# GLA intra-chunk scores and output regrouped from two heads per step to four heads per 128-token tile, with a small spacer tile in the constant pool

A Trainium2 kernel in Tile, reviewed for correctness before it was run.

## The reference

~~~python
import math
import jax, jax.numpy as jnp
from jax import lax
import numpy as np
D_MODEL = 1024
BATCH = 1
SEQ = 1024
DEPTH = 1
CHUNK = 64
Q_BLOCK = 128
EPS = 1e-6
D_MIX = D_MODEL
CONV_W = D_MIX // 4
CONV_K = 3
DIFF_HEADS = 4
DIFF_DH = D_MIX // 16
DIFF_DV = 2 * DIFF_DH
DIFF_W = DIFF_HEADS * DIFF_DV
GLA_HEADS = 4
GLA_DK = D_MIX // 16
GLA_DV = D_MIX // 16
GLA_W = GLA_HEADS * GLA_DV
GLA_RANK = 16
GLA_TAU = 16.0
D_FF = 4 * D_MODEL
SIZES = (CONV_W, CONV_W, CONV_W,
         DIFF_HEADS * 2 * DIFF_DH, DIFF_HEADS * 2 * DIFF_DH, DIFF_W,
         GLA_HEADS * GLA_DK, GLA_HEADS * GLA_DK, GLA_W, GLA_W, GLA_RANK)
D_IN = sum(SIZES)
SPLITS = tuple(int(s) for s in np.cumsum(SIZES)[:-1])
kernel_name = 'hybrid_conv_diffattn_gla_block'
def rms_norm(x, g):
    xf = x.astype(jnp.float32)
    y = xf * lax.rsqrt(jnp.mean(jnp.square(xf), axis=-1, keepdims=True) + EPS)
    return (y * g.astype(jnp.float32)).astype(x.dtype)
def short_conv(u, b_gate, c_gate, w):
    z = c_gate * u
    y = lax.conv_general_dilated(z, w.astype(z.dtype)[:, None, :], window_strides=(1,),
                                 padding=[(CONV_K - 1, 0)],
                                 dimension_numbers=('NWC', 'WIO', 'NWC'),
                                 feature_group_count=CONV_W)
    return b_gate * y
def diff_attention(q, k, v, q_g, k_g, lam, sub_g, lam_init):
    bsz, seq = q.shape[0], q.shape[1]
    q = rms_norm(q, q_g).astype(jnp.float32) * (DIFF_DH ** -0.5)
    k = rms_norm(k, k_g).astype(jnp.float32)
    v = v.astype(jnp.float32)
    nb = seq // Q_BLOCK
    qb = jnp.moveaxis(q.reshape(bsz, nb, Q_BLOCK, DIFF_HEADS, 2, DIFF_DH), 1, 0)
    pos = jnp.arange(seq)
    key_chunk = pos // CHUNK
    slopes = jnp.asarray([2.0 ** (-8.0 * (h + 1) / DIFF_HEADS) for h in range(DIFF_HEADS)],
                         dtype=jnp.float32)
    def block(args):
        q_blk, i = args
        tq = i * Q_BLOCK + jnp.arange(Q_BLOCK)
        dist = jnp.abs(tq[:, None] - pos[None, :]).astype(jnp.float32)
        visible = key_chunk[None, :] <= (tq // CHUNK)[:, None]
        bias = jnp.where(visible[None], -slopes[:, None, None] * dist[None], -jnp.inf)
        s = jnp.einsum('bqhcd,bkhcd->bchqk', q_blk, k) + bias
        p = jax.nn.softmax(s, axis=-1)
        a = p[:, 0] - lam * p[:, 1]
        return jnp.einsum('bhqk,bkhe->bqhe', a, v)
    o = lax.map(block, (qb, jnp.arange(nb)))
    o = jnp.moveaxis(o, 0, 1).reshape(bsz, seq, DIFF_HEADS, DIFF_DV)
    return rms_norm(o, sub_g) * (1.0 - lam_init)
def gla(q, k, v, g_out, a_lr, a_w, a_b, norm_g):
    bsz, seq = q.shape[0], q.shape[1]
    nc = seq // CHUNK
    shp_k = (bsz, nc, CHUNK, GLA_HEADS, GLA_DK)
    log_a = jax.nn.log_sigmoid((a_lr @ a_w + a_b).astype(jnp.float32)) / GLA_TAU
    b = jnp.cumsum(log_a.reshape(shp_k), axis=2)
    b_last = b[:, :, -1]
    qf = q.astype(jnp.float32).reshape(shp_k) * (GLA_DK ** -0.5)
    kf = k.astype(jnp.float32).reshape(shp_k)
    vf = v.astype(jnp.float32).reshape(bsz, nc, CHUNK, GLA_HEADS, GLA_DV)
    q_in = qf * jnp.exp(b)
    k_in = kf * jnp.exp(-b)
    k_end = kf * jnp.exp(b_last[:, :, None] - b)
    causal = jnp.tril(jnp.ones((CHUNK, CHUNK), dtype=bool))
    att = jnp.where(causal, jnp.einsum('bcthd,bcshd->bchts', q_in, k_in), 0.0)
    o_intra = jnp.einsum('bchts,bcshe->bcthe', att, vf)
    kv = jnp.einsum('bcshd,bcshe->bchde', k_end, vf)
    def step(state, inp):
        dec, kv_c = inp
        return dec[..., None] * state + kv_c, state
    s0 = jnp.zeros((bsz, GLA_HEADS, GLA_DK, GLA_DV), jnp.float32)
    _, s_prev = lax.scan(step, s0, (jnp.moveaxis(jnp.exp(b_last), 1, 0), jnp.moveaxis(kv, 1, 0)))
    o_inter = jnp.einsum('bcthd,bchde->bcthe', q_in, jnp.moveaxis(s_prev, 0, 1))
    o = (o_intra + o_inter).reshape(bsz, seq, GLA_HEADS, GLA_DV)
    o = rms_norm(o, norm_g).reshape(bsz, seq, GLA_W)
    return o * jax.nn.silu(g_out.astype(jnp.float32))
def setup_inputs(seed: int = 0) -> dict:
    key = jax.random.key(seed)
    ks = jax.random.split(key, 15)
    def nrm(k, shape, scale):
        return jax.random.normal(k, shape, jnp.float32) * scale
    return {
        'x': nrm(ks[0], (BATCH, SEQ, D_MODEL), 1.0),
        'ln1_g': 1.0 + nrm(ks[1], (DEPTH, D_MODEL), 0.02),
        'w_in': nrm(ks[2], (DEPTH, D_MODEL, D_IN), D_MODEL ** -0.5),
        'conv_w': nrm(ks[3], (DEPTH, CONV_K, CONV_W), CONV_K ** -0.5),
        'q_norm_g': 1.0 + nrm(ks[4], (DEPTH, DIFF_DH), 0.02),
        'k_norm_g': 1.0 + nrm(ks[5], (DEPTH, DIFF_DH), 0.02),
        'diff_lambda': nrm(ks[6], (DEPTH, 4, DIFF_DH), 0.1),
        'diff_subln_g': 1.0 + nrm(ks[7], (DEPTH, DIFF_DV), 0.02),
        'gla_alpha_w': nrm(ks[8], (DEPTH, GLA_RANK, GLA_HEADS * GLA_DK), GLA_RANK ** -0.5),
        'gla_alpha_b': nrm(ks[9], (DEPTH, GLA_HEADS * GLA_DK), 0.01),
        'gla_norm_g': 1.0 + nrm(ks[10], (DEPTH, GLA_DV), 0.02),
        'w_out': nrm(ks[11], (DEPTH, D_MIX, D_MODEL), D_MIX ** -0.5),
        'ln2_g': 1.0 + nrm(ks[12], (DEPTH, D_MODEL), 0.02),
        'w_mlp1': nrm(ks[13], (DEPTH, D_MODEL, D_FF), D_MODEL ** -0.5),
        'w_mlp2': nrm(ks[14], (DEPTH, D_FF, D_MODEL), D_FF ** -0.5),
    }
def reference(x, ln1_g, w_in, conv_w, q_norm_g, k_norm_g, diff_lambda, diff_subln_g,
              gla_alpha_w, gla_alpha_b, gla_norm_g, w_out, ln2_g, w_mlp1, w_mlp2):
    bsz, seq = x.shape[0], x.shape[1]
    for l in range(DEPTH):
        h = rms_norm(x, ln1_g[l])
        z = h @ w_in[l]
        (u, c_b, c_c, d_q, d_k, d_v, g_q, g_k, g_v, g_g, g_a) = jnp.split(z, SPLITS, axis=-1)
        y_conv = short_conv(u, c_b, c_c, conv_w[l])
        lam_init = 0.8 - 0.6 * math.exp(-0.3 * l)
        lp = diff_lambda[l].astype(jnp.float32)
        lam = jnp.exp(jnp.sum(lp[0] * lp[1])) - jnp.exp(jnp.sum(lp[2] * lp[3])) + lam_init
        y_diff = diff_attention(d_q.reshape(bsz, seq, DIFF_HEADS, 2, DIFF_DH),
                                d_k.reshape(bsz, seq, DIFF_HEADS, 2, DIFF_DH),
                                d_v.reshape(bsz, seq, DIFF_HEADS, DIFF_DV),
                                q_norm_g[l], k_norm_g[l], lam, diff_subln_g[l], lam_init)
        y_gla = gla(g_q, g_k, g_v, g_g, g_a, gla_alpha_w[l], gla_alpha_b[l], gla_norm_g[l])
        y = jnp.concatenate([y_conv.astype(x.dtype),
                             y_diff.reshape(bsz, seq, DIFF_W).astype(x.dtype),
                             y_gla.astype(x.dtype)], axis=-1)
        x = x + y @ w_out[l]
        h2 = rms_norm(x, ln2_g[l])
        x = x + jnp.square(jax.nn.relu(h2 @ w_mlp1[l])) @ w_mlp2[l]
    return x
_drawn_inputs = setup_inputs
def setup_inputs(seed=0):
    import zlib
    import numpy as np
    out = dict(_drawn_inputs(seed))
    spreads = {}
    factors = {'q_norm_g': 7.083,
     'k_norm_g': 6.072,
     'diff_subln_g': 5.63,
     'gla_alpha_b': 8.0,
     'gla_norm_g': 8.0,
     'ln2_g': 3.605}
    for name, (base, spread) in spreads.items():
        noise = np.random.default_rng([zlib.crc32(name.encode()), seed]).standard_normal(out[name].shape)
        drawn = base * np.exp(spread * noise) if base else spread * noise
        out[name] = __import__('jax').numpy.asarray(drawn.astype(out[name].dtype))
    for name, factor in factors.items():
        out[name] = (out[name] * factor).astype(out[name].dtype)
    return out
~~~

## The kernel before

This version passed the check below.

Parts that the change does not touch are left out, as marked.

~~~python
from contextlib import ExitStack
from itertools import chain
import concourse.bass as bass
import concourse.tile as tile
from concourse import mybir
from concourse._compat import with_exitstack
from concourse.masks import make_identity
F32 = mybir.dt.float32
F32R = mybir.dt.float32r
BF16 = mybir.dt.bfloat16
I32 = mybir.dt.int32
AF = mybir.ActivationFunctionType
ALU = mybir.AluOpType
AX = mybir.AxisListType
PSUM = bass.MemoryType.PSUM
DRAM = bass.MemoryType.DRAM
P = 128
T = 1024
D = 1024
NT = T // P
KC = D // P
DFF = 4096
EPS = 1e-6
HEADS = 4
LAM_INIT = 0.8 - 0.6
MASK_DIST = 3.0e37
C_U, C_B, C_C = 0, 256, 512
C_DQ, C_DK, C_DV = 768, 1280, 1792
C_GQ, C_GK, C_GV, C_GG, C_GA = 2304, 2560, 2816, 3072, 3328
@with_exitstack
def hybrid_block(ctx, tc, x, ln1_g, w_in, conv_w, q_norm_g, k_norm_g, diff_lambda, diff_subln_g,
                 gla_alpha_w, gla_alpha_b, gla_norm_g, w_out, ln2_g, w_mlp1, w_mlp2, out):
    nc = tc.nc
    x2, out2 = x[0], out[0]
    w_in, w_out, w_mlp1, w_mlp2 = w_in[0], w_out[0], w_mlp1[0], w_mlp2[0]
    const = ctx.enter_context(tc.tile_pool(name="const", bufs=1, side="left"))
    wpool = ctx.enter_context(tc.tile_pool(name="wpool", bufs=2, side="right"))
    act_cm = tc.tile_pool(name="act", bufs=4, side="left", reuse_waits="tile")
    actp = ctx.enter_context(act_cm)
    c1_cm = tc.tile_pool(name="c1", bufs=1, side="left", reuse_waits="tile")
    c1 = c1_cm.__enter__()
    stat_cm = tc.tile_pool(name="stat", bufs=2, side="left", reuse_waits="tile")
    stat = stat_cm.__enter__()
    cv_cm = tc.tile_pool(name="cv", bufs=3, side="left", reuse_waits="tile")
    cv = cv_cm.__enter__()
    psum = ctx.enter_context(tc.tile_pool(name="psum", bufs=1, space=PSUM))
    dram = ctx.enter_context(tc.tile_pool(name="dram", bufs=1, space=DRAM))
    def ps_mm():
        return psum.tile([P, 512], F32, name="ps_mm", tag="mm", bufs=3)
    def ps_s():
        return psum.tile([P, 512], F32, name="ps_s", tag="s", bufs=2)
    def ps_tr():
        return psum.tile([P, 512], F32, name="ps_tr", tag="tr", bufs=2)
    def ps_av():
        return psum.tile([P, 512], F32, name="ps_av", tag="av", bufs=1)
    def stage():
        return wpool.tile([P, 1024], F32, name="wst", tag="st", bufs=2)
    nc.scalar.preload_act_table_set("natural_log_exp_and_others")
    ident = const.tile([P, P], F32, name="ident")
    make_identity(nc, ident)
    def rstd_of(m, n, tag, stat=stat):
        ln = stat.tile([P, n], F32, name=f"ln_{tag}", tag=f"ln_{tag}")
        y = stat.tile([P, n], F32, name=f"y_{tag}", tag=f"y_{tag}")
        t = stat.tile([P, n], F32, name=f"t_{tag}", tag=f"t_{tag}")
        nc.scalar.activation(ln, m, AF.Ln)
        nc.scalar.activation(y, ln, AF.Exp, scale=-0.5)
        nc.vector.tensor_tensor(t, y, y, op=ALU.mult)
        nc.vector.tensor_tensor(t, t, m, op=ALU.mult)
        nc.vector.tensor_scalar(t, t, -0.5, 1.5, op0=ALU.mult, op1=ALU.add)
        nc.vector.tensor_tensor(y, y, t, op=ALU.mult)
        return y
    cum = c1.tile([P, P], F32, name="cum")
    nc.gpsimd.memset(cum, 1.0 / 16.0)
    nc.gpsimd.affine_select(cum, cum, pattern=[[1, P]], compare_op=ALU.is_ge, fill=0.0,
                            base=0, channel_multiplier=-1)
    nc.gpsimd.memset(cum[0:64, 64:128], 0.0)
    aw = c1.tile([17, 256], F32, name="aw")
    ydram = dram.tile([KC, P, T], F32, name="ydram")
    fdram = {i: dram.tile([DFF // 256, P, 512], F32, name=f"fdram{i}") for i in range(1, 8)}
    x1d = dram.tile([NT, P, D], F32, name="x1d")
    class BlockSums:
        def __init__(self, nm, w, step):
            r, c = w.shape[0] // 2, w.shape[1] // 2
            self.a = {11: w[0:r, 0:c], 21: w[0:r, c:2 * c], 12: w[r:2 * r, 0:c], 22: w[r:2 * r, c:2 * c]}
            self.s = {i: dram.tile([r, c], F32, name=f"{nm}{i}") for i in (5, 2, 4, 1)}
            self.rows = [slice(i, i + step) for i in range(0, r, step)]
        def steps(self):
            a, s = self.a, self.s
            for parts in (((s[5], a[21], a[22]), (s[2], a[12], a[22])), ((s[4], s[5], a[12]),), ((s[1], s[4], a[11]),)):
                for dst, src, _ in parts:
                    for o in self.rows:
                        yield nc.gpsimd.dma_start(dst[o, :], src[o, :])
                for dst, _, other in parts:
                    for o in self.rows:
                        yield nc.gpsimd.dma_start(dst[o, :], other[o, :], accum_op=ALU.add)
        def operand(self, i):
            return self.s[i] if i in self.s else self.a[{3: 11, 6: 21, 7: 12}[i]]
    sums1, sums2 = BlockSums("w1s", w_mlp1, 128), BlockSums("w2s", w_mlp2, 512)
    sum_steps = chain(sums1.steps(), sums2.steps())
    paced = const.tile([1, 1], F32, name="paced")
    def next_sum(when):
        g = nc.gpsimd.tensor_copy(paced, when)
        with tc.issue_after(g.ins):
            next(sum_steps)
    def split(hi, lo, src):
        nc.scalar.copy(hi, src)
        return nc.vector.tensor_tensor(lo, src, hi.bitcast(F32), op=ALU.subtract)
    def load_w(w, c0, ncol):
        wb = []
        for kh in range(2):
# ... lines 111 to 113 left out
            hi = wpool.tile([P, 4, 272], F32R, name="whi", tag="hi", bufs=4)
            lo = wpool.tile([P, 4, 272], F32R, name="wlo", tag="lo", bufs=4)
            split(hi[:, :, 0:256], lo[:, :, 0:256], st)
            if ncol > 256:
                sx = c1.tile([P, 4, ncol - 256], F32, name="sx", tag="sx", bufs=2)
# ... lines 119 to 122 left out
    def mm3(ps, lh, ll, rh, rl, first, last):
        nc.tensor.matmul(ps, lh, rl, start=first, stop=False)
        nc.tensor.matmul(ps, lh, rh, start=False, stop=False)
        return nc.tensor.matmul(ps, ll, rh, start=False, stop=last)
    def act_tiles(pool, nm):
        return [[(pool.tile([P, 4, 512], F32R, name=f"{nm}h", tag="ah"),
                  pool.tile([P, 4, 512], F32R, name=f"{nm}l", tag="al")) for kh in range(2)] for th in range(2)]
# ... lines 130 to 146 left out
    def norm_stats(ssq, nparts, stat):
        if nparts > 1:
            m0 = stat.tile([P, 1], F32, name="m0", tag="m0")
            nc.vector.tensor_reduce(m0, ssq, axis=AX.X, op=ALU.add)
        else:
            m0 = ssq
        m = stat.tile([P, 1], F32, name="mln", tag="mln")
        nc.vector.tensor_scalar(m, m0, 1.0 / D, EPS, op0=ALU.mult, op1=ALU.add)
        r = rstd_of(m, 1, "lnx", stat)
        return r
    def transposes(xn, act, tt, kh):
        th, o = tt // 4, (tt % 4) * P
        tp = ps_tr()
        for j in range(4):
            nc.tensor.transpose(tp[:, j * P:(j + 1) * P], xn[:, j * P:(j + 1) * P], ident)
        ah, al = act[th][kh]
        tv = tp.rearrange("p (c n) -> p c n", c=4)
        nc.scalar.copy(ah[:, :, o:o + P], tv)
        nc.vector.tensor_tensor(al[:, :, o:o + P], tv, ah[:, :, o:o + P].bitcast(F32), op=ALU.subtract)
    r1_cm = tc.tile_pool(name="r1", bufs=2, side="right", reuse_waits="tile")
    r1 = r1_cm.__enter__()
    gla_cm = tc.tile_pool(name="gla", bufs=1, side="right", reuse_waits="tile")
    gp = gla_cm.__enter__()
    def g4(nm):
        return gp.tile([P, 1024], F32, name=nm, tag="g4", bufs=8)
    def y_store(kc, th, yt):
        nc.scalar.dma_start(ydram[kc, :, th * 512:(th + 1) * 512], yt)
    def y_tile():
        return cv.tile([P, 512], F32, name="yt", tag="yt", bufs=2)
    def c4(nm):
        return cv.tile([P, T], F32, name=nm, tag="cz", bufs=3)
# ... lines 178 to 181 left out
    g1 = g4("g1")
    nc.sync.dma_start(g1, ln1_g[0:1, :].broadcast_to([P, D]))
    gate = [g4("gate") for _ in range(2)]
    alr = g4("alr")
    nc.gpsimd.memset(alr[0:17, :], 1.0)
    def x_tile(tt):
# ... lines 188 to 193 left out
        ssq = stat.tile([P, 2], F32, name="ssq1", tag="ssq1")
        xsq = gp.tile([P, D], BF16, name="tmp", tag="tmp", bufs=2)
        for i in range(np_):
            sl = slice(i * w, (i + 1) * w)
            nc.scalar.activation(xsq[:, sl], xt[:, sl], AF.Square, accum_out=ssq[:, i:i + 1])
        r = norm_stats(ssq[:, 0:np_], np_, stat)
        for i in range(np_):
            sl = slice(i * w, (i + 1) * w)
            nc.vector.scalar_tensor_tensor(xt[:, sl], xt[:, sl], r, g1[:, sl], op0=ALU.mult, op1=ALU.mult)
        for kh in range(2):
            transposes(xt[:, kh * 512:kh * 512 + 512], hT, tt, kh)
    def gate_tile(tt):
        i, th = tt % 4, tt // 4
        ps = gemm_b(wb, hT, tt, 272)
        a_t = gp.tile([P, 16], F32, name="a_t", tag="a_t", bufs=2)
        nc.scalar.copy(a_t, ps[:, 256:272])
        nc.scalar.copy(gate[th][:, i * 256:(i + 1) * 256], ps[:, 0:256])
        atp = ps_tr()
        nc.tensor.transpose(atp[0:16, 0:P], a_t, ident)
        nc.scalar.copy(alr[0:16, tt * P:(tt + 1) * P], atp[0:16, 0:P])
    wu = ps_av()
    for i in range(16):
        nc.tensor.transpose(wu[:, (i % 4) * P:(i % 4 + 1) * P], ident, ident)
    x_tile(0)
    wb = load_w(w_in, C_GG, 272)
    x_tile(1)
    for tt in range(NT):
        if tt + 2 < NT:
            x_tile(tt + 2)
        gate_tile(tt)
    nc.sync.dma_start(aw[0:16, :], gla_alpha_w[0])
    nc.sync.dma_start(aw[16:17, :], gla_alpha_b[0:1, :])
    rows = c1.tile([18, P], F32, name="rows")
    R_Q, R_K, R_SUB, R_GN, R_CW = 0, 1, 2, 3, 4
    for i in range(2):
        cs = slice(i * 64, (i + 1) * 64)
        nc.sync.dma_start(rows[R_Q:R_Q + 1, cs], q_norm_g[0:1, :])
        nc.sync.dma_start(rows[R_K:R_K + 1, cs], k_norm_g[0:1, :])
# ... lines 232 to 235 left out
    rows_ps = ps_tr()
    nc.tensor.transpose(rows_ps[:, 0:18], rows[0:18, :], ident[0:18, 0:18])
    g2c = const.tile([P, KC], F32, name="g2c")
    nc.vector.tensor_copy(g2c, rows_ps[:, 10:18])
    cols = c1.tile([P, 12], F32, name="cols")
    nc.vector.tensor_copy(cols[:, 0:10], rows_ps[:, 0:10])
    qg = c1.tile([P, 2], F32, name="qg")
# ... lines 243 to 246 left out
    lp = wpool.tile([1, 4, 64], F32, name="lp", tag="st")
    nc.sync.dma_start(lp, diff_lambda)
    lpp = wpool.tile([1, 2, 64], F32, name="lpp", tag="st")
    lpv = lp.rearrange("o (a b) d -> o a b d", b=2)
    nc.vector.tensor_tensor(lpp, lpv[:, :, 0, :], lpv[:, :, 1, :], op=ALU.mult)
    lsum = c1.tile([1, 4], F32, name="lsum")
    nc.vector.tensor_reduce(lsum[:, 0:2], lpp, axis=AX.X, op=ALU.add)
    e_base = c1.tile([1, 2], F32, name="e_base")
    nc.gpsimd.memset(e_base, 2.718281828459045)
    nc.gpsimd.tensor_tensor(lsum[:, 2:4], e_base, lsum[:, 0:2], op=ALU.pow)
    nlam1 = c1.tile([1, 2], F32, name="nlam1")
    nc.vector.tensor_tensor(nlam1[:, 0:1], lsum[:, 3:4], lsum[:, 2:3], op=ALU.subtract)
    nc.vector.tensor_scalar(nlam1[:, 1:2], nlam1[:, 0:1], -LAM_INIT, None, op0=ALU.add)
    ones1 = c1.tile([1, P], F32, name="ones1")
    nc.vector.memset(ones1, 1.0)
    nlam_ps = ps_tr()
    nc.tensor.matmul(nlam_ps[:, 0:1], ones1, nlam1[:, 1:2], start=True, stop=True)
    nlam = c1.tile([P, 1], F32, name="nlam")
    nc.vector.tensor_copy(nlam, nlam_ps[:, 0:1])
    la = [g4("la") for _ in range(2)]
    for j in range(4):
        ps = ps_s()
        for i in range(2):
            tt = 2 * j + i
            nc.tensor.matmul(ps[:, i * 256:(i + 1) * 256], alr[0:17, tt * P:(tt + 1) * P], aw,
                             start=True, stop=True)
        lv = la[j // 2][:, (j % 2) * 512:(j % 2) * 512 + 512]
        tmp = gp.tile([P, 512], F32, name="tmp", tag="tmp", bufs=2)
        nc.scalar.copy(lv, ps)
        nc.vector.scalar_tensor_tensor(tmp, lv, -1.0, lv, op0=ALU.mult, op1=ALU.min)
        nc.scalar.activation(tmp, tmp, AF.Exp)
        nc.scalar.activation(tmp, tmp, AF.Ln, bias=1.0)
        nc.vector.scalar_tensor_tensor(lv, lv, 0.0, tmp, op0=ALU.min, op1=ALU.subtract)
    eb = [g4("eb") for _ in range(2)]
    enb = [g4("enb") for _ in range(2)]
    dec = [c1.tile([P, 16], F32, name=f"dec{p}") for p in range(2)]
    for pr in range(2):
        for th in range(2):
            ps = ps_s()
            for i in range(4):
                tt = th * 4 + i
                c0 = (tt % 4) * 256 + pr * P
                nc.tensor.matmul(ps[:, i * P:(i + 1) * P], la[tt // 4][:, c0:c0 + P], cum, start=True, stop=True)
            nc.scalar.activation(eb[pr][:, th * 512:(th + 1) * 512], ps, AF.Exp)
            nc.scalar.activation(enb[pr][:, th * 512:(th + 1) * 512], ps, AF.Exp, scale=-1.0)
        nc.vector.tensor_copy(dec[pr], eb[pr].rearrange("p (c t) -> p c t", t=64)[:, :, 63])
    wb = load_w(w_in, C_GV, 256)
    gv = r1.tile([P, NT, 256], F32, name="gv", tag="v")
    for tt in range(NT):
        ps = gemm_b(wb, hT, tt)
        nc.scalar.copy(gv[:, tt, :], ps[:, 0:256])
        next_sum(gv[0:1, tt, 0:1])
    wb = load_w(w_in, C_GK, 256)
    kE = [g4("kE") for _ in range(2)]
    for pr in range(2):
        for th in range(2):
            ts_ = slice(th * 512, (th + 1) * 512)
            ps = gemm_a(wb, pr * P, P, hT, th)
            nc.vector.tensor_tensor(enb[pr][:, ts_], ps, enb[pr][:, ts_], op=ALU.mult)
            ke = gp.tile([P, 512], F32, name="tmp", tag="tmp", bufs=2)
            nc.vector.tensor_tensor(ke.rearrange("p (c t) -> p c t", t=64),
                                    enb[pr][:, ts_].rearrange("p (c t) -> p c t", t=64),
                                    dec[pr][:, th * 8:th * 8 + 8].unsqueeze(2).broadcast_to([P, 8, 64]), op=ALU.mult)
            tp = ps_tr()
            for i in range(4):
                nc.tensor.transpose(tp[:, i * P:(i + 1) * P], ke[:, i * P:(i + 1) * P], ident)
            nc.scalar.copy(kE[pr][:, ts_], tp)
    S = [g4("S") for _ in range(2)]
    for pr in range(2):
        nc.gpsimd.memset(S[pr][:, 0:64], 0.0)
        kv = [ps_s(), ps_s()]
        for c in range(15):
            tt, po = c // 2, (c % 2) * 64
            for hh in range(2):
                nc.tensor.matmul(kv[c % 2][hh * 64:hh * 64 + 64, tt * 64:tt * 64 + 64],
                                 kE[pr][po:po + 64, tt * P + hh * 64:tt * P + hh * 64 + 64],
                                 gv[po:po + 64, tt, pr * P + hh * 64:pr * P + hh * 64 + 64],
                                 start=True, stop=True)
        for c in range(15):
            nxt = S[pr][:, (c + 1) * 64:(c + 2) * 64]
# ... lines 327 to 329 left out
            else:
                nc.vector.scalar_tensor_tensor(nxt, S[pr][:, c * 64:(c + 1) * 64], dec[pr][:, c:c + 1],
                                               kvc, op0=ALU.mult, op1=ALU.add)
    wb = load_w(w_in, C_GQ, 256)
    for pr in range(2):
        for th in range(2):
            ts_ = slice(th * 512, (th + 1) * 512)
            ps = gemm_a(wb, pr * P, P, hT, th)
            nc.vector.scalar_tensor_tensor(eb[pr][:, ts_], ps, 0.125, eb[pr][:, ts_], op0=ALU.mult, op1=ALU.mult)
    for j in range(4):
        gv_ = gate[j // 2][:, (j % 2) * 512:(j % 2) * 512 + 512]
        sg = gp.tile([P, 512], F32, name="sg", tag="tmp", bufs=2)
        nc.scalar.activation(sg, gv_, AF.Exp, scale=-1.0)
        nc.vector.tensor_scalar(sg, sg, 1.0, None, op0=ALU.add)
        nc.vector.reciprocal(sg, sg)
        nc.vector.tensor_tensor(gv_, gv_, sg, op=ALU.mult)
    def qk_steps(c0, nm, got):
        wb = load_w(w_in, c0, 256)
        raw = r1.tile([P, NT, 256], F32, name=nm, tag="raw")
        got.append(raw)
        ss = stat.tile([P, 32], F32, name="ssqk", tag="ssqk", bufs=4)
        for tt in range(NT):
            ps = gemm_b(wb, hT, tt)
            nc.scalar.copy(raw[:, tt, :], ps[:, 0:256])
            sq = r1.tile([P, 256], F32, name="sqa", tag="sqa")
            nc.scalar.activation(sq, ps[:, 0:256], AF.Square)
            nc.vector.tensor_reduce(ss[:, tt * 4:tt * 4 + 4], sq.rearrange("p (h e) -> p h e", e=64),
                                    axis=AX.X, op=ALU.add)
            if tt % 4 == 3:
                th = tt // 4
                mq = stat.tile([P, 16], F32, name="mq", tag="mq")
                nc.vector.tensor_scalar(mq, ss[:, th * 16:th * 16 + 16], 1.0 / 64, EPS, op0=ALU.mult, op1=ALU.add)
                rq = rstd_of(mq, 16, "q16")
                for i in range(4):
                    rv = raw[:, th * 4 + i, :].rearrange("p (a e) -> p a e", e=64)
                    nc.vector.tensor_tensor(rv, rv, rq[:, i * 4:i * 4 + 4].unsqueeze(2).broadcast_to([P, 4, 64]),
                                            op=ALU.mult)
            yield
    def v_steps(pair, got):
        wb = load_w(w_in, C_DV + pair * 256, 256)
        v = r1.tile([P, NT, 256], F32, name="dv", tag="v")
        got.append(v)
        for tt in range(NT):
            ps = gemm_b(wb, hT, tt)
            nc.scalar.copy(v[:, tt, :], ps[:, 0:256])
            yield
    def run(steps):
        for _ in steps:
            pass
    def qk_raw(c0, nm):
        got = []
        run(qk_steps(c0, nm, got))
        return got[0]
    def v_proj(pair):
        got = []
        run(v_steps(pair, got))
        return got[0]
    qkv01 = []
    steps01 = chain(qk_steps(C_DQ, "qraw", qkv01), qk_steps(C_DK, "kraw", qkv01), v_steps(0, qkv01))
    attb = [gp.tile([P, 2, P], F32, name=f"att{i}") for i in range(4)]
    for a in attb:
        nc.gpsimd.memset(a, 0.0)
    og = [c4("og") for _ in range(2)]
    ssg = c1.tile([P, 32], F32, name="ssg")
    maskv = cum.bitcast(I32).unsqueeze(1).broadcast_to([P, 2, P])
    next(steps01)
    def gla_scores(g):
        tt, hh = g // 2, g % 2
        tsl, po = slice(tt * P, (tt + 1) * P), hh * 64
        ps = ps_s()
        for pr in range(2):
            nc.tensor.matmul(ps[:, pr * P:(pr + 1) * P], enb[pr][po:po + 64, tsl], eb[pr][po:po + 64, tsl],
                             start=True, stop=True)
        nc.vector.copy_predicated(attb[g % 4], maskv, ps[:, 0:256].rearrange("p (h t) -> p h t", h=2))
    def gla_out(g):
        tt, hh = g // 2, g % 2
        po, att = hh * 64, attb[g % 4]
        ov = og[tt // 4][:, (tt % 4) * 256:(tt % 4) * 256 + 256].rearrange("p (r h e) -> p r h e", r=2, h=2)
        po_ = ps_tr()
        for pr in range(2):
            os_ = slice(pr * 64, (pr + 1) * 64)
            h0 = pr * P + hh * 64
            nc.tensor.matmul(po_[:, os_], att[:, pr, :], gv[:, tt, h0:h0 + 64], start=True, stop=False)
            for i in range(2):
                c = tt * 2 + i
                nc.tensor.matmul(po_[i * 64:(i + 1) * 64, os_],
                                 eb[pr][po:po + 64, c * 64:(c + 1) * 64],
                                 S[pr][po:po + 64, c * 64:(c + 1) * 64], start=False, stop=True)
        sq = gp.tile([P, P], F32, name="sqg", tag="sqg", bufs=2)
        nc.scalar.copy(ov[:, :, hh, :], po_[:, 0:P].rearrange("p (r e) -> p r e", r=2))
        nc.scalar.activation(sq, po_[:, 0:P], AF.Square)
        nc.vector.tensor_reduce(ssg[:, tt * 4:tt * 4 + 4].rearrange("p (r h) -> p r h", r=2)[:, :, hh],
                                sq.rearrange("p (r e) -> p r e", r=2), axis=AX.X, op=ALU.add)
        next_sum(ssg[0:1, tt * 4 + hh:tt * 4 + hh + 1])
    gla_scores(0)
    for g in range(2 * NT):
        if g + 1 < 2 * NT:
            gla_scores(g + 1)
        next(steps01)
        gla_out(g)
    for th in range(2):
        mg = stat.tile([P, 16], F32, name="mg", tag="mg")
        nc.vector.tensor_scalar(mg, ssg[:, th * 16:th * 16 + 16], 1.0 / 64, EPS, op0=ALU.mult, op1=ALU.add)
        rg = rstd_of(mg, 16, "g16")
        ov = og[th].rearrange("p (a e) -> p a e", e=64)
        nc.vector.tensor_tensor(ov, ov, rg.unsqueeze(2).broadcast_to([P, 16, 64]), op=ALU.mult)
        nc.vector.tensor_tensor(og[th], og[th], gate[th], op=ALU.mult)
        for pr in range(2):
            tp = ps_tr()
            for i in range(4):
                nc.tensor.transpose(tp[:, i * P:(i + 1) * P], og[th][:, i * 256 + pr * P:i * 256 + pr * P + P], ident)
            yt = y_tile()
            nc.scalar.activation(yt, tp, AF.Copy, scale=gn_col)
            y_store(6 + pr, th, yt)
    run(steps01)
    q01, k01, v01 = qkv01
    gla_cm.__exit__(None, None, None)
    att_cm = tc.tile_pool(name="attp", bufs=2, side="right", reuse_waits="tile")
    ap = att_cm.__enter__()
    bias = c4("bias")
    nc.gpsimd.iota(bias, pattern=[[-1, T]], base=T - P, channel_multiplier=1, allow_small_or_imprecise_dtypes=True)
    nc.vector.scalar_tensor_tensor(bias, bias, -1.0, bias, op0=ALU.mult, op1=ALU.max)
    nc.vector.memset(bias[0:64, T - 64:T], MASK_DIST)
    nc.vector.tensor_scalar(bias, bias, -0.25, None, op0=ALU.mult)
    def attention(h, qkv, bias):
        q, k, v = qkv
        hh = h % 2
        qs, khh, kll = [], [], []
        for c in range(2):
            qs.append(ap.tile([P, T], F32R, name="qs", tag="qs"))
            khh.append(ap.tile([P, T], F32R, name="khh", tag="khh"))
            kll.append(ap.tile([P, T], F32R, name="kll", tag="kll"))
        own = (slice(0, 64), slice(64, 128))
        for th in range(2):
            cs = slice(th * 512, (th + 1) * 512)
            tp = ps_tr()
            for i in range(4):
                nc.tensor.transpose(tp[:, i * P:(i + 1) * P], q[:, th * 4 + i, hh * P:hh * P + P], ident)
            for c in range(2):
                a_, b_ = own[c], own[1 - c]
# ... lines 470 to 473 left out
            for i in range(4):
                nc.tensor.transpose(tp[:, i * P:(i + 1) * P], k[:, th * 4 + i, hh * P:hh * P + P], ident)
            for c in range(2):
                a_, b_ = own[c], own[1 - c]
# ... lines 478 to 483 left out
        ss = stat.tile([P, NT], F32, name="sso", tag="sso")
        Z = stat.tile([P, NT, 2], F32, name="Z", tag="Z")
        for i in range(NT):
            n = P * (i + 1)
            off = T - P - P * i
            mx = stat.tile([P, 4], F32, name="mx", tag="mx", bufs=4)
            pc = []
            for c in range(2):
                p_ = ap.tile([P, T], F32, name="p", tag="p", bufs=4)
# ... lines 493 to 495 left out
                for j in range(nh):
                    w = min(512, n - j * 512)
                    ps = ps_s()
                    qi = qs[c][:, i * P:(i + 1) * P]
                    nc.tensor.matmul(ps[:, 0:w], qi, kll[c][:, j * 512:j * 512 + w], start=True, stop=False)
                    nc.tensor.matmul(ps[:, 0:w], qi, khh[c][:, j * 512:j * 512 + w], start=False, stop=True)
                    acc = mx[:, 2 + c:3 + c] if j < nh - 1 else mx[:, c:c + 1]
                    nc.vector.tensor_tensor_reduce(out=p_[:, j * 512:j * 512 + w], in0=ps[:, 0:w],
                                                   in1=bias[:, off + j * 512:off + j * 512 + w], scale=1.0,
                                                   scalar=prev, op0=ALU.add, op1=ALU.max, accum_out=acc)
                    prev = acc
            nm = stat.tile([P, 2], F32, name="nm", tag="nm", bufs=4)
# ... lines 508 to 511 left out
            co = stat.tile([P, 2], F32, name="co", tag="co", bufs=4)
            nc.vector.reciprocal(co[:, 0:1], Z[:, i, 1:2])
            nc.vector.scalar_tensor_tensor(co[:, 1:2], Z[:, i, 0:1], nlam, co[:, 0:1], op0=ALU.mult, op1=ALU.mult)
            nc.vector.scalar_tensor_tensor(pc[0][:, 0:n], pc[1][:, 0:n], co[:, 1:2], pc[0][:, 0:n],
                                           op0=ALU.mult, op1=ALU.add)
            av = ps_av()
            for b0 in range(0, i + 1, 4):
                nb = min(4, i + 1 - b0)
                tp = ps_tr()
                for b in range(nb):
                    nc.tensor.transpose(tp[:, b * P:(b + 1) * P], pc[0][:, (b0 + b) * P:(b0 + b + 1) * P], ident)
                aT = ap.tile([P, 512], F32, name="aT", tag="aT", bufs=2)
                if (b0 // 4 + i) % 2 == 0:
                    nc.scalar.copy(aT[:, 0:nb * P], tp[:, 0:nb * P])
                else:
                    nc.vector.tensor_copy(aT[:, 0:nb * P], tp[:, 0:nb * P])
                for b in range(nb):
                    kb = b0 + b
                    nc.tensor.matmul(av[:, 0:P], aT[:, b * P:(b + 1) * P], v[:, kb, hh * P:hh * P + P],
                                     start=(kb == 0), stop=(kb == i))
            nc.scalar.copy(o[:, i, :], av[:, 0:P])
            nc.scalar.activation(av[:, 0:P], av[:, 0:P], AF.Square, accum_out=ss[:, i:i + 1])
            next_sum(ss[0:1, i:i + 1])
        z2 = stat.tile([P, NT], F32, name="z2", tag="z2")
        nc.vector.tensor_tensor(z2, Z[:, :, 0], Z[:, :, 0], op=ALU.mult)
        nc.vector.tensor_scalar(z2, z2, EPS, None, op0=ALU.mult)
        mo = stat.tile([P, NT], F32, name="mo", tag="mo")
        nc.vector.scalar_tensor_tensor(mo, ss, 1.0 / P, z2, op0=ALU.mult, op1=ALU.add)
        ro = rstd_of(mo, NT, "o8")
        nc.vector.tensor_tensor(o, o, ro.unsqueeze(2).broadcast_to([P, NT, P]), op=ALU.mult)
        for th in range(2):
            tp = ps_tr()
            for i in range(4):
                nc.tensor.transpose(tp[:, i * P:(i + 1) * P], o[:, th * 4 + i, :], ident)
            yt = y_tile()
            nc.scalar.activation(yt, tp, AF.Copy, scale=sub_col)
# ... lines 548 to 559 left out
    zs = r1.tile([P, 2, T], F32, name="zs", tag="v")
    wb = load_w(w_in, C_U, 256)
    for m in range(2):
        for th in range(2):
            ps = gemm_a(wb, m * P, P, hT, th)
            nc.scalar.copy(zs[:, m, th * 512:(th + 1) * 512], ps)
    attention(3, (q23, k23, v23), bias)
    wb = load_w(w_in, C_C, 256)
    accs = []
    for m in range(2):
# ... lines 570 to 577 left out
        nc.vector.tensor_scalar(acc, z, wk[2], None, op0=ALU.mult)
        nc.vector.scalar_tensor_tensor(acc[:, 1:T], z[:, 0:T - 1], wk[1], acc[:, 1:T], op0=ALU.mult, op1=ALU.add)
        nc.vector.scalar_tensor_tensor(acc[:, 2:T], z[:, 0:T - 2], wk[0], acc[:, 2:T], op0=ALU.mult, op1=ALU.add)
    att_cm.__exit__(None, None, None)
    r1_cm.__exit__(None, None, None)
    yp_cm = tc.tile_pool(name="yp", bufs=4, side="right", reuse_waits="tile")
# ... lines 584 to 590 left out
    def load_wo0(j):
        return load_wo(j, 0, wpool.tile([P, 2, 512], F32R, name="woh", tag="hi", bufs=4),
                       wpool.tile([P, 2, 512], F32R, name="wol", tag="lo", bufs=4))
# ... lines 594 to 610 left out
    xp_cm = tc.tile_pool(name="xp", bufs=1, side="left", reuse_waits="tile")
    xp = xp_cm.__enter__()
    def act_f32(nm, tag):
        return actp.tile([P, 4, 512], F32, name=nm, tag=tag)
    def act_pair(pool, nm):
        return (pool.tile([P, 4, 512], F32R, name=f"{nm}h", tag="ah"), pool.tile([P, 4, 512], F32R, name=f"{nm}l", tag="al"))
    wo[0].update({j: load_wo0(j) for j in (2, 0)})
    x1 = {}
    def x1_tile(tt):
        x1[tt] = xp.tile([P, D], F32, name="x1", tag="x1", bufs=4)
# ... lines 621 to 624 left out
    for j in (3, 1, 2, 0):
        js = slice((j % 2) * 2, (j % 2) * 2 + 2)
        wo[1][j] = load_wo(j, 1, wo1[j // 2][0][:, js, :], wo1[j // 2][1][:, js, :])
    x1_tile(2)
    b21, b11, b12, b22 = act_f32("b21", "ah"), act_f32("b11", "ah"), act_f32("b12", "al"), act_f32("b22", "al")
    hb = ((b11, b21), (b12, b22))
    H = {}
    g2 = xp.tile([P, D], F32, name="g2")
    nc.sync.dma_start(g2, ln2_g[0:1, :].broadcast_to([P, D]))
    ss2 = xp.tile([P, NT, 2], F32, name="ss2")
    def h2_tile(tt):
        r = norm_stats(ss2[:, tt, :], 2, xp)
        th, o = tt // 4, (tt % 4) * P
        osl = slice(o, o + P)
        for kh in range(2):
            ksl = slice(kh * 512, kh * 512 + 512)
            xn = xp.tile([P, 512], F32, name="xn", tag="xn", bufs=2)
            nc.vector.scalar_tensor_tensor(xn, x1[tt][:, ksl], r, g2[:, ksl], op0=ALU.mult, op1=ALU.mult)
            tp = ps_tr()
            for j in range(4):
                t_ = nc.tensor.transpose(tp[:, j * P:(j + 1) * P], xn[:, j * P:(j + 1) * P], ident)
            nc.scalar.copy(hb[th][kh][:, :, osl], tp.rearrange("p (c n) -> p c n", c=4))
        nc.sync.dma_start(x1d[tt], x1[tt])
        return t_.ins
    def h2_first():
        for i in (6, 5):
            H[i] = act_pair(yp, f"H{i}")
        for i in range(4):
            o = slice(i * P, (i + 1) * P)
            d6 = xp.tile([P, 4, P], F32, name="d6", tag="xn", bufs=2)
            nc.vector.tensor_tensor(d6, b11[:, :, o], b21[:, :, o], op=ALU.subtract)
            split(*[v[:, :, o] for v in H[6]], d6)
            split(*[v[:, :, o] for v in H[5]], b21[:, :, o])
    def h2_diffs(i):
        o = slice(i * P, (i + 1) * P)
        nc.vector.tensor_tensor(b11[:, :, o], b11[:, :, o], b12[:, :, o], op=ALU.subtract)
        nc.vector.tensor_tensor(b21[:, :, o], b21[:, :, o], b11[:, :, o], op=ALU.subtract)
# ... lines 662 to 671 left out
    NB = 3
    waiting = []
    for tt, nh in [(t, h) for h in range(2) for t in range(NB)] + [(t, h) for t in range(NB, NT) for h in range(2)]:
        if tt not in x1:
            x1_tile(tt)
        ps = gemm_o(tt, nh)
        xv = x1[tt][:, nh * 512:nh * 512 + 512]
        nc.vector.tensor_tensor(xv, xv, ps, op=ALU.add)
        nc.scalar.activation(ps, xv, AF.Square, accum_out=ss2[:, tt, nh:nh + 1])
        if waiting:
            t = waiting.pop(0)
# ... lines 683 to 689 left out
    def h2_sums():
# ... lines 691 to 694 left out
        H[2] = act_pair(actp, "H2")
        parts = (slice(0, 3 * P), slice(3 * P, 4 * P))
        for o in parts:
            split(*[v[:, :, o] for v in H[3]], b12[:, :, o])
# ... lines 699 to 705 left out
    NQ = DFF // 512
    def w1_operand(q, i):
        st = stage().rearrange("p (c n) -> p c n", c=4)
        nc.sync.dma_start(st, sums1.operand(i)[:, q * 256:(q + 1) * 256].rearrange("(c p) n -> p c n", p=P))
        hi = wpool.tile([P, 4, 256], F32R, name="w1h", tag="hi", bufs=4)
        lo = wpool.tile([P, 4, 256], F32R, name="w1l", tag="lo", bufs=4)
# ... lines 712 to 714 left out
    def prod(w, e, i, tag, bufs):
        nonlocal last_mm
        ps = psum.tile([P, 512], F32, name="psp", tag=tag, bufs=bufs)
        es = slice(e * P, (e + 1) * P)
        for kc in range(4):
            last_mm = mm3(ps, w[0][:, kc, es], w[1][:, kc, es], H[i][0][:, kc, :], H[i][1][:, kc, :], kc == 0, kc == 3)
        return ps
    BANKS = {6: ("mm", 3), 5: ("s", 2), 3: ("mm", 3), 7: ("tr", 2), 2: ("mm", 3), 4: ("tr", 2), 1: ("s", 2)}
# ... lines 723 to 727 left out
    with tc.issue_after(last_mm.ins):
        h2_end = h2_tile(NT - 1)
    with tc.issue_after(h2_end):
        pre[0, 5] = [prod(pw[0, 5], e, 5, "s", 2) for e in range(2)]
    h2_sums()
    xp_cm.__exit__(None, None, None)
    fp_cm = tc.tile_pool(name="fp", bufs=4, side="left", reuse_waits="tile")
    fp = fp_cm.__enter__()
    gsum = [actp.tile([P, 4, 512], F32, name=f"gsum{t}", tag=t) for t in ("ah", "al")]
    ng = 0
    def ftile(nm):
        return fp.tile([P, 512], F32, name=nm, tag=nm)
# ... lines 740 to 745 left out
    def relu2_s(r):
        nc.scalar.activation(r, r, AF.Relu)
        nc.scalar.activation(r, r, AF.Square)
    def f_store(i, mp, r):
        nc.sync.dma_start(fdram[i][mp], r)
    def tadd(dst, a_, b_, op=ALU.add):
        nc.vector.tensor_tensor(dst, a_, b_, op=op)
    def out65(mp, ps6, ps5):
        s6, s5, r5 = ftile("s6"), ftile("s5"), ftile("r5")
        nc.scalar.copy(s6, ps6)
        tadd(r5, ps5, s6)
        nc.scalar.copy(s5, ps5)
        relu2_v(r5)
        f_store(5, mp, r5)
        return s6, s5, r5
    NPRE = 2
# ... lines 762 to 765 left out
    for q in range(NQ):
# ... lines 767 to 772 left out
        for e in range(2):
            s6, s5, r5 = f[e]
            s3 = ftile("s3")
            s3s.append(s3)
            nc.scalar.copy(s3, p3[e])
            tadd(s5, p3[e], s5, ALU.subtract)
        p7 = prods(q, 7)
# ... lines 780 to 796 left out
        for e in range(2):
# ... lines 798 to 809 left out
            f_store(2, mp, d2)
        next_sum(f[0][2][0:1, 0:1])
    fp_cm.__exit__(None, None, None)
    x3p = ctx.enter_context(tc.tile_pool(name="x3p", bufs=1, side="left", reuse_waits="tile"))
    x3 = [x3p.tile([P, D], F32, name=f"x3_{tt}") for tt in range(NT)]
    NC2 = DFF // 2 // 512
    LAND = [(yp, "ah"), (yp, "al"), (actp, "ah"), (actp, "al")]
    nland = 0
    def land(nm):
# ... lines 819 to 821 left out
        return pool.tile([P, 4, 512], F32, name=nm, tag=tag)
# ... lines 823 to 827 left out
    def wsplit2(src):
        hi = wpool.tile([P, 2, 512], F32R, name="o2h", tag="hi", bufs=4)
        lo = wpool.tile([P, 2, 512], F32R, name="o2l", tag="lo", bufs=4)
        split(hi, lo, src)
        return hi, lo
    SUB, ADD = ALU.subtract, ALU.add
# ... lines 834 to 841 left out
    def mac(banks, k, i, j, fo, wo):
        o = slice(i * P, (i + 1) * P)
        mm3(banks[i], fo[0][:, j, o], fo[1][:, j, o], wo[0][:, j, :], wo[1][:, j, :], k == 0, k == 4 * NC2 - 1)
    def finish(banks, dests, done, i):
# ... lines 846 to 853 left out
    for ip, (op, dests, done) in enumerate(plan):
        banks = [psum.tile([P, 512], F32, name="pso", tag=t, bufs=n) for t, n in sets[ip % 2]]
        for c in range(NC2):
            w, f = load2(op, c)
            if ip == 0 and c == NC2 - 1:
                for tt in range(NT):
                    nc.sync.dma_start(x3[tt], x1d[tt])
            for jj in range(2):
# ... lines 862 to 877 left out
_INS = ['x', 'ln1_g', 'w_in', 'conv_w', 'q_norm_g', 'k_norm_g', 'diff_lambda', 'diff_subln_g',
        'gla_alpha_w', 'gla_alpha_b', 'gla_norm_g', 'w_out', 'ln2_g', 'w_mlp1', 'w_mlp2']
_OUTS = [((1, 1024, 1024), 'float32')]
def kernel(**inputs):
# ... lines 882 to 888 left out
    for name in _INS:
        a = _np.ascontiguousarray(inputs[name])
        arrays[f"in_{name}_dram"] = a
        args.append(nc.dram_tensor(f"in_{name}_dram", a.shape, _mybir.dt.from_np(a.dtype), kind="ExternalInput").ap())
    for i, (shape, dtype) in enumerate(_OUTS):
        dt = _mybir.dt.from_np(_np.dtype(dtype))
        args.append(nc.dram_tensor(f"out_{i}_dram", shape, dt, kind="ExternalOutput").ap())
# ... lines 896 to 901 left out
~~~

## The change

The change processes all four GLA heads of a 128-token tile in one step, where the earlier code made a separate pass for each `hh`. Scores for four heads fill one PSUM bank and are masked by a single `copy_predicated`. The four head outputs share one PSUM tile and are evacuated by one copy, one square and one reduce. This halves the number of ScalarE and VectorE instructions in the GLA loop while keeping the interleave with `steps01` and the pacing of `next_sum`.

~~~diff
--- before.py
+++ after.py
@@ -55,8 +55,9 @@
         return psum.tile([P, 512], F32, name="ps_av", tag="av", bufs=1)
     def stage():
         return wpool.tile([P, 1024], F32, name="wst", tag="st", bufs=2)
     nc.scalar.preload_act_table_set("natural_log_exp_and_others")
+    const.tile([P, 8], F32, name="gap")
     ident = const.tile([P, P], F32, name="ident")
     make_identity(nc, ident)
     def rstd_of(m, n, tag, stat=stat):
         ln = stat.tile([P, n], F32, name=f"ln_{tag}", tag=f"ln_{tag}")
@@ -385,49 +386,53 @@
         run(v_steps(pair, got))
         return got[0]
     qkv01 = []
     steps01 = chain(qk_steps(C_DQ, "qraw", qkv01), qk_steps(C_DK, "kraw", qkv01), v_steps(0, qkv01))
-    attb = [gp.tile([P, 2, P], F32, name=f"att{i}") for i in range(4)]
+    attb = [gp.tile([P, 4, P], F32, name=f"att{i}") for i in range(2)]
     for a in attb:
         nc.gpsimd.memset(a, 0.0)
     og = [c4("og") for _ in range(2)]
     ssg = c1.tile([P, 32], F32, name="ssg")
-    maskv = cum.bitcast(I32).unsqueeze(1).broadcast_to([P, 2, P])
+    maskv = cum.bitcast(I32).unsqueeze(1).broadcast_to([P, 4, P])
     next(steps01)
-    def gla_scores(g):
-        tt, hh = g // 2, g % 2
-        tsl, po = slice(tt * P, (tt + 1) * P), hh * 64
+    def gla_scores(tt):
+        tsl = slice(tt * P, (tt + 1) * P)
         ps = ps_s()
-        for pr in range(2):
-            nc.tensor.matmul(ps[:, pr * P:(pr + 1) * P], enb[pr][po:po + 64, tsl], eb[pr][po:po + 64, tsl],
-                             start=True, stop=True)
-        nc.vector.copy_predicated(attb[g % 4], maskv, ps[:, 0:256].rearrange("p (h t) -> p h t", h=2))
-    def gla_out(g):
-        tt, hh = g // 2, g % 2
-        po, att = hh * 64, attb[g % 4]
-        ov = og[tt // 4][:, (tt % 4) * 256:(tt % 4) * 256 + 256].rearrange("p (r h e) -> p r h e", r=2, h=2)
+        for hh in range(2):
+            po = hh * 64
+            for pr in range(2):
+                o = (pr * 2 + hh) * P
+                nc.tensor.matmul(ps[:, o:o + P], enb[pr][po:po + 64, tsl], eb[pr][po:po + 64, tsl],
+                                 start=True, stop=True)
+        nc.vector.copy_predicated(attb[tt % 2], maskv, ps.rearrange("p (h t) -> p h t", h=4))
+    def gla_out(tt):
+        att = attb[tt % 2]
         po_ = ps_tr()
-        for pr in range(2):
-            os_ = slice(pr * 64, (pr + 1) * 64)
-            h0 = pr * P + hh * 64
-            nc.tensor.matmul(po_[:, os_], att[:, pr, :], gv[:, tt, h0:h0 + 64], start=True, stop=False)
-            for i in range(2):
-                c = tt * 2 + i
-                nc.tensor.matmul(po_[i * 64:(i + 1) * 64, os_],
-                                 eb[pr][po:po + 64, c * 64:(c + 1) * 64],
-                                 S[pr][po:po + 64, c * 64:(c + 1) * 64], start=False, stop=True)
-        sq = gp.tile([P, P], F32, name="sqg", tag="sqg", bufs=2)
-        nc.scalar.copy(ov[:, :, hh, :], po_[:, 0:P].rearrange("p (r e) -> p r e", r=2))
-        nc.scalar.activation(sq, po_[:, 0:P], AF.Square)
-        nc.vector.tensor_reduce(ssg[:, tt * 4:tt * 4 + 4].rearrange("p (r h) -> p r h", r=2)[:, :, hh],
-                                sq.rearrange("p (r e) -> p r e", r=2), axis=AX.X, op=ALU.add)
-        next_sum(ssg[0:1, tt * 4 + hh:tt * 4 + hh + 1])
+        for h in range(4):
+            nc.tensor.matmul(po_[:, h * 64:(h + 1) * 64], att[:, h, :], gv[:, tt, h * 64:(h + 1) * 64],
+                             start=True, stop=False)
+        for hh in range(2):
+            po = hh * 64
+            for pr in range(2):
+                os_ = slice((pr * 2 + hh) * 64, (pr * 2 + hh + 1) * 64)
+                for i in range(2):
+                    c = tt * 2 + i
+                    nc.tensor.matmul(po_[i * 64:(i + 1) * 64, os_],
+                                     eb[pr][po:po + 64, c * 64:(c + 1) * 64],
+                                     S[pr][po:po + 64, c * 64:(c + 1) * 64], start=False, stop=True)
+        sq = gp.tile([P, 256], F32, name="sqg", tag="sqg", bufs=2)
+        nc.scalar.copy(og[tt // 4][:, (tt % 4) * 256:(tt % 4) * 256 + 256], po_[:, 0:256])
+        nc.scalar.activation(sq, po_[:, 0:256], AF.Square)
+        nc.vector.tensor_reduce(ssg[:, tt * 4:tt * 4 + 4], sq.rearrange("p (r e) -> p r e", r=4), axis=AX.X, op=ALU.add)
+        for h in range(2):
+            next_sum(ssg[0:1, tt * 4 + h:tt * 4 + h + 1])
     gla_scores(0)
-    for g in range(2 * NT):
-        if g + 1 < 2 * NT:
-            gla_scores(g + 1)
-        next(steps01)
-        gla_out(g)
+    for tt in range(NT):
+        for _ in range(2):
+            next(steps01)
+        gla_out(tt)
+        if tt + 1 < NT:
+            gla_scores(tt + 1)
     for th in range(2):
         mg = stat.tile([P, 16], F32, name="mg", tag="mg")
         nc.vector.tensor_scalar(mg, ssg[:, th * 16:th * 16 + 16], 1.0 / 64, EPS, op0=ALU.mult, op1=ALU.add)
         rg = rstd_of(mg, 16, "g16")
~~~

## The check

The check is the build for the chip, then a run in the instruction-level simulator with its race detector on. The run must end, and the outputs must be finite and agree with the reference within bounds. The ways it can end:

A. it passes
B. a data race: two accesses to the same memory (SBUF, PSUM or DRAM) that nothing orders, a PSUM bank conflict among them
C. a semaphore race: a wait that different increments can meet, or an increment or clear that is not ordered with a wait and can change what the wait sees
D. deadlock or hang: instructions wait on each other for ever, whether the build finds the cycle, the simulator stops, or the run times out
E. NaN or inf turns up in an output or on the way
F. wrong values: finite, but they differ from the reference by more than the check allows
G. a read of memory that was never written or still holds another tile's data, or an access out of bounds
H. the build refuses the kernel: no space, an operand or instruction that the hardware rules do not allow, or a check of the builder such as low-precision accumulation
I. the chip stops the program with an error

## The review, before the run

**Accumulation groups in `po_` (least trusted).** `po_ = ps_tr()` is one 2 KiB bank, and the four heads use columns 0–255 of it. The new code first runs, for h = 0..3, `nc.tensor.matmul(po_[:, h * 64:(h + 1) * 64], att[:, h, :], ..., start=True, stop=False)`. Only afterwards does it issue the inter-chunk matmuls with `start=False, stop=True`.

The Trainium skill's PSUM page says a start matmul clears the written-bits of the whole bank over every quadrant it writes, not only its own columns. Each intra matmul writes 128 partitions, so all four quadrants are cleared each time.

- After h=0, the bits of columns 0–63 are set.
- h=1 clears them and sets 64–127. h=2 clears those and sets 128–191.
- h=3 clears again, so only columns 192–255 remain set.
- The inter matmuls for hh=0 go to heads 0 and 2, and those for hh=1 go to heads 1 and 3.
- Heads 0, 1 and 2 find their bits clear and overwrite. Their `att @ v` term is lost. Only head 3 accumulates.

The old loop did the start matmul and both accumulating matmuls for one `pr` before the next `start=True`. A later clear therefore hit only finished columns, whose data survives a clear of bits.

**Size of the error.** For tile 0, chunk 0, `S[pr][:, 0:64]` is zero, so heads 0–2 come out as 0 for the first 64 tokens. Later tokens lose the whole within-chunk contribution. The RMS norm rescales what remains, and `gla_norm_g` is about 8, so the error reaches `w_out` at full scale.

Nothing becomes non-finite. `mg` is at least EPS, so `Ln` stays finite, and rstd is about 1000 multiplied by 0.

**Row tiles sharing a bank.** `gla_scores` now puts operands at partitions 0–63 (hh=0) and 64–127 (hh=1) into one `ps` bank. The inter matmuls do the same in `po_`. The old code gave each `hh` its own bank. The skill's PSUM page warns that different row tiles writing one bank and quadrant at once collide. The columns are disjoint and all the writes come from TensorE, so an ordinary memory race is unlikely to be reported. A bank-conflict report remains the second suspicion.

**Indices.** Scores use `o = (pr * 2 + hh) * P`, so `att[:, h, :]` with h = 2·pr + hh matches `gv` columns h·64 (formerly pr·128 + hh·64). The `og` and `ssg` orders are unchanged. Safe.

**Coverage and uninitialised reads.** The four score matmuls fill all 512 columns of `ps` before `copy_predicated` reads them. `attb` is zeroed by memset. `po_[:, 0:256]` is fully written. Safe.

**Buffer reuse.** `attb[tt % 2]` is rewritten by `gla_scores(tt+2)`, which is issued after `gla_out(tt+1)`. Tile tracks the write-after-read against `gla_out(tt)`. `ps_s` and `ps_tr` keep two slots each, and every tile has a consumer. No cycle found.

**Counts.** `steps01` has 24 yields. The loop takes 1 + 8·2 = 17 before and after the change, and `run(steps01)` takes the rest. `next_sum` is called 8·2 = 16 times, as before. Its sources, `ssg` columns tt·4 and tt·4+1, are written by the preceding reduce.

**Space.** `attb` stays at 4 KiB (2 × 2 KiB against 4 × 1 KiB). `sqg` grows by 1 KiB over its two slots. The `gla` pool is then about 42.1 KiB: g4 32, tmp 4, att 4, sqg 2, plus a_t. It is replaced on the same side by `attp`, which needs at least 44 KiB while the same other pools are open. So it fits.

**The `gap` tile.** It is never written or read and adds 32 bytes. It should have no effect on values. The builder might object to an unused tile, but that is unlikely.

**Operand rules.** `copy_predicated` takes one PSUM tensor, and its mask is a broadcast view as before with 4 in place of 2. Each matmul's two operands start on the same partition.

Chances: A 7%, B 9%, C 1%, D 1%, E 1%, F 76%, G 1%, H 3%, I 1%.

Forecast: F.

## The result

The version failed with a data race.

~~~text
PsumBankConflict: PSUM bank conflict (core 0): PE WRITE(ps_s_1450) and the earlier PE WRITE(ps_s_1450) both use PSUM bank 6, partitions 0-31, and nothing orders them: the earlier instruction is PE instruction #825 and engine PE is only synchronized with PE instructions through #790. PSUM collision: two Tensor Engine matmuls from different row tiles (stationary operands at SBUF partitions 0 and 64, tiling mode 64x128) write the same PSUM bank quadrant (partitions 0-127 and 0-127) without ordering. The PE array runs different row tiles of one tiling mode concurrently; on trn2 this is NRT error 1004 (PSUM_COLLISION) at 4 or more fp32 columns per matmul and silently wrong sums at 1-2 columns. Order the two with a semaphore wait, or put them on different banks. (neuron-cc's scheduler fences such pairs, in a pass concourse does not run; Tile serializes the accesses to each PSUM bank.)
Prior Instruction I-1452 :  PE Matmult out=[dt.float32@ps_s_1450_set+256:[[512, 128], [1, 128]]] in=[dt.float32@eb_744_set:[[1024, 64], [1, 128]], dt.float32@enb_746_set:[[1024, 64], [1, 128]]] start_tensor_calc=True stop_tensor_calc=True tile_size=(64, 128) tile_position=(0, 0) 
Current Instruction I-1453 :  PE Matmult out=[dt.float32@ps_s_1450_set+128:[[512, 128], [1, 128]]] in=[dt.float32@eb_743_set+65536:[[1024, 64], [1, 128]], dt.float32@enb_745_set+65536:[[1024, 64], [1, 128]]] start_tensor_calc=True stop_tensor_calc=True tile_size=(64, 128) tile_position=(64, 0) 
~~~

## The repair

A later version passed the same check. Against the failing version:

~~~diff
--- before.py
+++ after.py
@@ -381,56 +381,58 @@
         got = []
         run(qk_steps(c0, nm, got))
         return got[0]
     def v_proj(pair):
         got = []
         run(v_steps(pair, got))
         return got[0]
     qkv01 = []
     steps01 = chain(qk_steps(C_DQ, "qraw", qkv01), qk_steps(C_DK, "kraw", qkv01), v_steps(0, qkv01))
-    attb = [gp.tile([P, 4, P], F32, name=f"att{i}") for i in range(2)]
+    attb = [gp.tile([P, 2, P], F32, name=f"att{i}") for i in range(4)]
     for a in attb:
         nc.gpsimd.memset(a, 0.0)
     og = [c4("og") for _ in range(2)]
     ssg = c1.tile([P, 32], F32, name="ssg")
-    maskv = cum.bitcast(I32).unsqueeze(1).broadcast_to([P, 4, P])
+    maskv = cum.bitcast(I32).unsqueeze(1).broadcast_to([P, 2, P])
     next(steps01)
     def gla_scores(tt):
         tsl = slice(tt * P, (tt + 1) * P)
-        ps = ps_s()
+        ps = [ps_s(), ps_s()]
+        for pr in range(2):
+            for hh in range(2):
+                po = hh * 64
+                nc.tensor.matmul(ps[hh][:, pr * P:(pr + 1) * P], enb[pr][po:po + 64, tsl], eb[pr][po:po + 64, tsl],
+                                 start=True, stop=True)
         for hh in range(2):
-            po = hh * 64
+            nc.vector.copy_predicated(attb[tt % 2 * 2 + hh], maskv, ps[hh][:, 0:256].rearrange("p (h t) -> p h t", h=2))
+    def gla_out(tt):
+        po_ = [ps_tr(), ps_tr()]
+        for hh in range(2):
             for pr in range(2):
-                o = (pr * 2 + hh) * P
-                nc.tensor.matmul(ps[:, o:o + P], enb[pr][po:po + 64, tsl], eb[pr][po:po + 64, tsl],
-                                 start=True, stop=True)
-        nc.vector.copy_predicated(attb[tt % 2], maskv, ps.rearrange("p (h t) -> p h t", h=4))
-    def gla_out(tt):
-        att = attb[tt % 2]
-        po_ = ps_tr()
-        for h in range(4):
-            nc.tensor.matmul(po_[:, h * 64:(h + 1) * 64], att[:, h, :], gv[:, tt, h * 64:(h + 1) * 64],
-                             start=True, stop=False)
+                h0 = pr * P + hh * 64
+                nc.tensor.matmul(po_[hh][:, pr * 64:(pr + 1) * 64], attb[tt % 2 * 2 + hh][:, pr, :], gv[:, tt, h0:h0 + 64],
+                                 start=pr == 0, stop=False)
+        for pr in range(2):
+            for i in range(2):
+                c = tt * 2 + i
+                for hh in range(2):
+                    po = hh * 64
+                    nc.tensor.matmul(po_[hh][i * 64:(i + 1) * 64, pr * 64:(pr + 1) * 64],
+                                     eb[pr][po:po + 64, c * 64:(c + 1) * 64],
+                                     S[pr][po:po + 64, c * 64:(c + 1) * 64], start=False, stop=pr == 1)
+        ov = og[tt // 4][:, (tt % 4) * 256:(tt % 4) * 256 + 256].rearrange("p (r h e) -> p r h e", r=2, h=2)
         for hh in range(2):
-            po = hh * 64
-            for pr in range(2):
-                os_ = slice((pr * 2 + hh) * 64, (pr * 2 + hh + 1) * 64)
-                for i in range(2):
-                    c = tt * 2 + i
-                    nc.tensor.matmul(po_[i * 64:(i + 1) * 64, os_],
-                                     eb[pr][po:po + 64, c * 64:(c + 1) * 64],
-                                     S[pr][po:po + 64, c * 64:(c + 1) * 64], start=False, stop=True)
-        sq = gp.tile([P, 256], F32, name="sqg", tag="sqg", bufs=2)
-        nc.scalar.copy(og[tt // 4][:, (tt % 4) * 256:(tt % 4) * 256 + 256], po_[:, 0:256])
-        nc.scalar.activation(sq, po_[:, 0:256], AF.Square)
-        nc.vector.tensor_reduce(ssg[:, tt * 4:tt * 4 + 4], sq.rearrange("p (r e) -> p r e", r=4), axis=AX.X, op=ALU.add)
-        for h in range(2):
-            next_sum(ssg[0:1, tt * 4 + h:tt * 4 + h + 1])
+            sq = gp.tile([P, P], F32, name="sqg", tag="sqg", bufs=2)
+            nc.scalar.copy(ov[:, :, hh, :], po_[hh][:, 0:P].rearrange("p (r e) -> p r e", r=2))
+            nc.scalar.activation(sq, po_[hh][:, 0:P], AF.Square)
+            nc.vector.tensor_reduce(ssg[:, tt * 4:tt * 4 + 4].rearrange("p (r h) -> p r h", r=2)[:, :, hh],
+                                    sq.rearrange("p (r e) -> p r e", r=2), axis=AX.X, op=ALU.add)
+            next_sum(ssg[0:1, tt * 4 + hh:tt * 4 + hh + 1])
     gla_scores(0)
     for tt in range(NT):
         for _ in range(2):
             next(steps01)
         gla_out(tt)
         if tt + 1 < NT:
             gla_scores(tt + 1)
     for th in range(2):
         mg = stat.tile([P, 16], F32, name="mg", tag="mg")
~~~

## Which parts matter

Each of these was run through the same check:

- only the part of the repair at lines 390 to 390 (from `attb = [gp.tile([P, 4, P], F32, name=f"att{i}") for i in range(2)]`) of the failing version: was refused by the build ("AssertionError: copy_predicated free size mismatch: AP[0] has 256 elements per partition, AP[1] has 512 elements per partition /   line 902, in kernel: hybrid_block(tc, *args) /   line 428, in hybrid_block: gla_scores(0)")
- only the part of the repair at lines 395 to 395 (from `maskv = cum.bitcast(I32).unsqueeze(1).broadcast_to([P, 4, P])`) of the failing version: was refused by the build ("AssertionError: copy_predicated free size mismatch: AP[0] has 512 elements per partition, AP[1] has 256 elements per partition /   line 902, in kernel: hybrid_block(tc, *args) /   line 428, in hybrid_block: gla_scores(0)")
- only the part of the repair at lines 399 to 427 (from `ps = ps_s()`) of the failing version: was refused by the build ("AssertionError: copy_predicated free size mismatch: AP[0] has 512 elements per partition, AP[2] has 256 elements per partition /   line 904, in kernel: hybrid_block(tc, *args) /   line 430, in hybrid_block: gla_scores(0)")
- the repair without its part at lines 390 to 390 (from `attb = [gp.tile([P, 4, P], F32, name=f"att{i}") for i in range(2)]`) of the failing version: was refused by the build ("AssertionError: copy_predicated free size mismatch: AP[0] has 512 elements per partition, AP[1] has 256 elements per partition /   line 904, in kernel: hybrid_block(tc, *args) /   line 430, in hybrid_block: gla_scores(0)")
- the repair without its part at lines 395 to 395 (from `maskv = cum.bitcast(I32).unsqueeze(1).broadcast_to([P, 4, P])`) of the failing version: was refused by the build ("AssertionError: copy_predicated free size mismatch: AP[0] has 256 elements per partition, AP[1] has 512 elements per partition /   line 904, in kernel: hybrid_block(tc, *args) /   line 430, in hybrid_block: gla_scores(0)")
- the repair without its part at lines 399 to 427 (from `ps = ps_s()`) of the failing version: was refused by the build ("AssertionError: copy_predicated free size mismatch: AP[0] has 256 elements per partition, AP[2] has 512 elements per partition /   line 902, in kernel: hybrid_block(tc, *args) /   line 428, in hybrid_block: gla_scores(0)")

## Why

**The fault.** `gla_scores(tt)` takes one bank with `ps = ps_s()` and loops `hh` outside `pr`. `po = hh * 64` selects the operand rows, and `o = (pr * 2 + hh) * P` selects the columns of that single bank. With `po` 0 the 64-row stationary operand sits at SBUF partition 0. With `po` 64 it sits at partition 64. These are two row tiles of the PE array, and both write all 128 partitions of one bank.

The four matmuls run in this order:

1. hh=0, pr=0: columns 0–127, row tile 0.
2. hh=0, pr=1: columns 256–383, row tile 0.
3. hh=1, pr=0: columns 128–255, row tile 64.
4. hh=1, pr=1: columns 384–511, row tile 64.

The message names the second and third. I-1452 writes `ps_s_1450_set+256` at `tile_position=(0, 0)`. I-1453 writes `ps_s_1450_set+128` at `tile_position=(64, 0)`. The operand offset 65536 is 64 rows of 1024 elements, and neither operand has a column offset, so `tsl` starts at 0. This is the call `gla_scores(0)`, before any `gla_out`.

No wait stands between the two: PE is synchronized with itself only through #790, and the earlier write is #825. Program order on PE does not satisfy the rule, because row tiles of one tiling mode run concurrently. Disjoint columns do not help, because the rule is per bank and quadrant.

Before the change, each `gla_scores(g)` had one `hh` and its own `ps_s()`, so a bank held one row tile at a time. Merging the heads removed that separation.

**A second site.** The failing `gla_out` has the same shape. Its `start=False` matmuls with `po` 0, then `po` 64, all write the one `po_`. By the same rule those with the same `i`, which write the same quadrants, would conflict; the run stopped earlier, so this is not run.

**A second fault.** `gla_out` also issues four `start=True` matmuls into one bank before any inter-chunk matmul. The Trainium skill's "PSUM — Partial Sum Buffer" page says a start clears the written-bits of the whole bank over the quadrants written. Heads 0 to 2 would then lose their intra-chunk term when the `start=False` matmuls arrive. No run shows this.

**The repair.** `ps = [ps_s(), ps_s()]`, indexed `ps[hh]`, gives each row tile its own score bank; this removes the reported conflict. `po_ = [ps_tr(), ps_tr()]`, indexed `po_[hh]`, does the same for the 64-row output matmuls. `start=pr == 0` leaves one bit-clearing matmul per output bank, ahead of all accumulation into it, so it answers the second fault. These lines cure the cause: the two row tiles no longer share a bank.

The four `attb` tiles and the two-wide `maskv` follow from splitting the scores. The part runs show only this coupling. Every partial repair was refused with a `copy_predicated` free-size mismatch, so none separates the score banks from the output banks or from the start flags.

The smaller `sq`, the split copy, square and reduce, and the moved `next_sum` follow from there being two output banks. The unused `gap` tile and the new loop order remain in the passing version, so they are not the cause.

**Not settled.** The message says Tile serializes accesses to each PSUM bank, yet it found no ordering here; why none was made for this PE pair is not shown. Whether the failing version would also have given wrong values once the conflict was removed is not run.

## On a chip

Very likely yes: the tool message gives NRT error 1004 for this pattern at 4 or more fp32 columns per matmul, and these write 128 each; the Trainium skill's PSUM page reports the same as measured on trn2. Whether these particular matmuls would overlap in time on a chip was not run. Separately, by the same page, the four starts in one output bank would lose partial sums without any error.

## The review in hindsight

The review named the cause but chose another letter. Under "Row tiles sharing a bank" it saw that `gla_scores` puts operands at partitions 0–63 and 64–127 into one bank, and that the old code gave each `hh` its own.

Its sentence "The columns are disjoint and all the writes come from TensorE, so an ordinary memory race is unlikely to be reported." is about an ordinary memory race, and the report was not one. What went wrong is the weight: the bank conflict was kept as "the second suspicion", with 9% on B. The warning it had just cited is per bank and quadrant, and is about two TensorE writes. `ps[:, o:o + P]` covers partitions 0–127 for both values of `po`, and nothing in the loop makes hh=1 wait for hh=0.

It also did not ask which fault comes first. `gla_scores(0)` is called before any `gla_out`, so this conflict is met before the accumulation it ranked highest, and before any output is compared.

The written-bits argument follows from the rules, and the repair's `start=pr == 0` fits it, but no run tested it. Its account of the index mapping, the 17 steps and the 16 `next_sum` calls holds.

## What to carry to other kernels

When a change packs several small matmuls into one PSUM bank, list the stationary operand's start partition for each writer. If two differ within one tiling mode and write the same quadrant, and nothing orders the writes, give each row tile its own bank; disjoint columns and a shared engine are no excuse. In the same pass, count the `start=True` matmuls in each bank: by the Trainium skill's PSUM page, each one clears the written-bits of every group still open in the quadrants it writes.
